# A change to a kernel

A Trainium2 kernel in raw Bass for eight cores. Each change is traced through the code before it is run; then its result is given, and at the end why.

## The inputs

From the reference program:

~~~python
D_MODEL = 1024
BATCH = 4
SEQ = 8192
DEPTH = 1
MLA_HEADS = 8
MLA_Q_LORA = 256
MLA_KV_LORA = 128
MLA_NOPE = 64
MLA_ROPE = 32
MLA_V = 64
SWA_HEADS = 8
SWA_KV_HEADS = 2
SWA_HEAD_DIM = 64
WINDOW = 128
BLOCK = 128
REL_BUCKETS = 32
REL_MAX_DIST = 128
ROPE_THETA = 10000.0
EPS = 1e-6
MLA_WIDTH = MLA_HEADS * MLA_V
SWA_WIDTH = SWA_HEADS * SWA_HEAD_DIM
MIX_WIDTH = MLA_WIDTH + SWA_WIDTH
IN_SPLITS = (MLA_Q_LORA, MLA_KV_LORA, MLA_ROPE,
             SWA_HEADS * SWA_HEAD_DIM, SWA_KV_HEADS * SWA_HEAD_DIM, SWA_KV_HEADS * SWA_HEAD_DIM,
             MIX_WIDTH)
IN_WIDTH = sum(IN_SPLITS)
def setup_inputs(seed: int = 0) -> dict:
    key = jax.random.key(seed)
    ks = jax.random.split(key, 16)
    f32 = jnp.float32
    x = jax.random.normal(ks[0], (BATCH, SEQ, D_MODEL), f32)
    offset = jax.random.randint(ks[1], (BATCH, 1), 0, 1024, dtype=jnp.int32)
    positions = (offset + jnp.arange(SEQ, dtype=jnp.int32)[None, :]).astype(jnp.int32)
    norm_gain = 1.0 + 0.05 * jax.random.normal(ks[2], (DEPTH, D_MODEL), f32)
    w_in = jax.random.normal(ks[3], (DEPTH, D_MODEL, IN_WIDTH), f32) * D_MODEL ** -0.5
    q_a_norm = 1.0 + 0.05 * jax.random.normal(ks[4], (DEPTH, MLA_Q_LORA), f32)
    w_q_b = jax.random.normal(ks[5], (DEPTH, MLA_Q_LORA, MLA_HEADS * (MLA_NOPE + MLA_ROPE)), f32) * MLA_Q_LORA ** -0.5
    kv_a_norm = 1.0 + 0.05 * jax.random.normal(ks[6], (DEPTH, MLA_KV_LORA), f32)
    w_kv_b = jax.random.normal(ks[7], (DEPTH, MLA_KV_LORA, MLA_HEADS * (MLA_NOPE + MLA_V)), f32) * MLA_KV_LORA ** -0.5
    sinks = jax.random.normal(ks[8], (DEPTH, SWA_HEADS), f32)
    rel_bias = 0.5 * jax.random.normal(ks[9], (REL_BUCKETS, SWA_HEADS), f32)
    w_out = jax.random.normal(ks[10], (DEPTH, MIX_WIDTH, D_MODEL), f32) * MIX_WIDTH ** -0.5
    final_norm = 1.0 + 0.05 * jax.random.normal(ks[11], (D_MODEL,), f32)
    return {"x": x, "positions": positions, "norm_gain": norm_gain, "w_in": w_in,
            "q_a_norm": q_a_norm, "w_q_b": w_q_b, "kv_a_norm": kv_a_norm, "w_kv_b": w_kv_b,
            "sinks": sinks, "rel_bias": rel_bias, "w_out": w_out, "final_norm": final_norm}
~~~

## The kernel

This version passes the check below. Parts that the changes do not touch are left out, as marked.

~~~python
import math
from contextlib import ExitStack
import numpy as np
import concourse.bass as bass
import concourse.mybir as mybir
from concourse.bass_utils import run_bass_kernel_spmd
F32 = mybir.dt.float32
BF16 = mybir.dt.bfloat16
I32 = mybir.dt.int32
AF = mybir.ActivationFunctionType
ALU = mybir.AluOpType
D_MODEL = 1024
# ... lines 13 to 17 left out
SBUF_END = 229376
# ... lines 19 to 25 left out
    def wait_ge(self, sem, v):
        if v > self.passed.get(sem.name, 0):
            self.passed[sem.name] = v
            self.e.wait_ge(sem, v)
def t5_thresholds():
    n = np.arange(0, 512)
    nf = np.maximum(n, 1).astype(np.float32)
    large = 16 + (np.log(nf / np.float32(16)) / np.float32(math.log(128 / 16)) * np.float32(16)).astype(np.int32)
    large = np.minimum(large, 31)
    b = np.where(n < 16, n, large)
    return [int(np.min(n[b >= k])) for k in range(1, 32)]
def step_plan(NSL):
    NT = 2 * NSL
    out = []
    seq = [0]
    def put(t, *entry):
        seq[0] += 1
        out.append((t, seq[0], entry))
    put(-60, "sq", 0, 0), put(-60, "sq", 0, 1), put(-60, "sq", 0, 2), put(-60, "sq", 0, 3)
    put(-40, "ss", 0), put(-39, "rs", 0)
    for kc in range(8):
# ... lines 47 to 49 left out
    base0 = 0.0
    for j in range(NSL + 1):
        a, o = 2 * j, 2 * j + 1
        groups = []
        if j < NSL:
            base = [("kv", a), ("kr", a), ("ks", a)]
# ... lines 56 to 58 left out
            for h in range(8):
# ... lines 60 to 62 left out
                if h in (3, 5, 7):
                    base += [("qs", j, h // 2)]
            costs = [{"kvss": 1, "qss": 2, "qh": 2}.get(b[0], 8) for b in base]
            tot, acc = sum(costs), 0
            for b, c in zip(base, costs):
                groups.append((acc / tot, b, c))
                acc += c
            if a + 2 < NT:
# ... lines 71 to 78 stand in the diff
            for n in range(8):
                f0 = 0.04 + 0.90 * n / 8
                groups.append((f0, ("sc", j - 1, n // 2, n % 2, 0), 1))
                groups.append((f0 + 0.02, ("sc", j - 1, n // 2, n % 2, 1), 1))
                groups.append((f0 + 0.13, ("pv", j - 1, n // 2, n % 2), 2))
        groups.sort(key=lambda g: g[0])
        L = sum(g[2] for g in groups)
        acc = base0
# ... lines 87 to 91 left out
        for b, t in done.items():
            if b[0] == "kvss":
                put(t + 8, "kvn", b[1])
            elif b[0] == "qss":
                put(t + 8, "qn", b[1])
            elif b[0] == "gate":
                put(t + 9, "sg", b[1], b[2])
            elif b[0] == "pv":
                put(t + 3, "yr", b[1], b[2], b[3])
                put(t + 10, "y", b[1], b[2], b[3])
            elif b[0] == "ss":
                put(t + 1, "rs", b[1])
# ... lines 104 to 111 stand in the diff
                put(base0 + (0.60 + 0.04 * k) * L, "sq", o + 2, k)
            t0 = max(base0 + 0.74 * L, done[("ss", a + 2)] + 9)
            for kc in range(8):
                put(t0 + 3 * kc, "h", a + 2, kc)
            t0 = max(t0 + 25, done[("ss", o + 2)] + 9)
            for kc in range(8):
                put(t0 + 3 * kc, "h", o + 2, kc)
        base0 = acc
# ... lines 120 to 127 left out
    for pos, en in enumerate(plan):
        if en[0] in GROUPS:
# ... lines 130 to 144 left out
def build(S):
    NSL = S // 1024
    NT = 2 * NSL
    TO = NSL * 512
    NB = max(1, NT // 4)
    SCALE = float((64 + 32) ** -0.5)
    nc = bass.Bass("TRN2", target_bir_lowering=False)
    def din(name, shape, dt=F32):
# ... lines 153 to 165 stand in the diff
    w3g_in = din("w3g", [128, 8 * 1024])
# ... lines 167 to 174 stand in the diff
    g_dram = nc.dram_tensor("g_spill", [NSL, 128, 8, 512], BF16, kind="Internal").ap()
    kr_dram = nc.dram_tensor("kr_spill", [32, S], BF16, kind="Internal").ap()
    tab_dram = nc.dram_tensor("tab_spill", [NT, 64, 512], F32, kind="Internal").ap()
    uid = [0]
    def SB(name, shape, dt, off):
        assert off % 32 == 0, (name, off)
        nb = int(np.prod(shape[1:])) * (2 if dt == BF16 else 4)
        assert SBUF_BASE <= off and off + nb <= SBUF_END, (name, off, nb)
        uid[0] += 1
        return nc.alloc_sbuf_tensor_at("%s_%d" % (name, uid[0]), list(shape), dt, offset=off)
    class Arena:
# ... lines 186 to 188 left out
        def get(self, name, shape, dt):
            nb = int(np.prod(shape[1:])) * (2 if dt == BF16 else 4)
            nb = (nb + 31) // 32 * 32
            t = SB(name, shape, dt, self.p)
            self.p += nb
            assert self.p <= self.end, (name, self.p, self.end)
            return t
    with ExitStack() as st:
        PSX = [st.enter_context(nc.psum_tensor("psx%d" % i, [128, 1024], F32)) for i in range(4)]
        def bank(i):
            return PSX[i // 2][:, (i % 2) * 512:(i % 2) * 512 + 512]
# ... lines 200 to 215 stand in the diff
        WKV = ca.get("wkv", [128, 1024], BF16)
        KVN = ca.get("kvn", [128, S], BF16)
        A0 = ca.p
        XT = [ca.get("xt%d" % i, [128, 8, 512], F32) for i in range(2)]
# ... lines 220 to 222 left out
        WA = ca.get("wa", [128, 8, 448], BF16)
        W2 = ca.get("w2", [128, 8, 256], BF16)
        WQ = ca.get("wq", [128, 2, 1024], BF16)
        B0 = ca.p
        W3Q = ca.get("w3q", [128, 8, 512], BF16)
        W3G = ca.get("w3g", [128, 8, 1024], BF16)
# ... lines 229 to 235 stand in the diff
        EB = ca.get("eb", [128, 2, 8, 128], F32)
        tmp_off = ca.p
# ... lines 238 to 240 left out
        GT = [ca.get("gt%d" % i, [128, 512], F32) for i in range(2)]
        YS = ca.get("ys", [128, 4, 128], BF16)
        RS = ca.get("rs", [128, 512], F32)
        TABO = ca.get("tabo", [128, 512], F32)
        TABX = ca.get("tabx", [128, 512], F32)
        T2 = ca.get("t2", [32, 512], F32)
        SQ2 = ca.get("sq2", [128, 2, 512], BF16)
        RS2 = ca.get("rs2", [128, 512], F32)
# ... lines 249 to 251 left out
        POSF = ta.get("posf", [128, 512], F32)
        ANG = ta.get("ang", [128, 512], F32)
        KI = ta.get("ki", [128, 512], I32)
        KF = ta.get("kf", [128, 512], F32)
        COS = ta.get("cos", [128, 512], F32)
        SIN = ta.get("sin", [128, 512], F32)
# ... lines 258 to 272 stand in the diff
        pa = Arena(A0, B0)
        KT = [pa.get("kt%d" % i, [128, S], BF16) for i in range(2)]
        VP = pa.get("vp", [128, S // 128, 3, 64], BF16)
        PT = [pa.get("pt%d" % i, [128, 2, 512], BF16) for i in range(3)]
        QR = [pa.get("qr%d" % i, [128, 2, 512], BF16) for i in range(4)]
        pb = Arena(B0, SBUF_END)
        YT = pb.get("yt", [128, 4, TO], BF16)
        WO = pb.get("wo", [128, 8, 1024], BF16)
# ... lines 281 to 285 left out
        JNK = pb.get("jnk", [128, 1024], BF16)
        RC = pb.get("rc", [128, 512], F32)
        s_cin = sem("const_loaded")
        s_const = sem("pool_const_made")
        s_wa = sem("wa_loaded")
        s_w2 = sem("w2_loaded")
        s_w3q = sem("w3q_loaded")
        s_w3g = sem("w3g_loaded")
# ... lines 294 to 300 stand in the diff
        s_tabo = sem("own_table_loaded")
        s_tabx = sem("other_table_loaded")
        s_esk = sem("exp_sinks_made")
        s_gqs = sem("query_gain_made")
# ... lines 305 to 310 stand in the diff
        s_rs = sem("rs_made")
        s_h = sem("h_piece_made")
# ... lines 313 to 317 left out
        s_vs1 = sem("vs_ones_set")
# ... lines 319 to 327 left out
        s_vp1 = sem("vp_ones_made")
        s_ql = [sem("q%d_loaded" % i) for i in range(4)]
        s_gl = [sem("g%d_loaded" % i) for i in range(2)]
        s_xo = [sem("xo%d_loaded" % i) for i in range(2)]
# ... lines 332 to 348 left out
        for en in plan:
# ... lines 350 to 357 left out
        for en in plan:
# ... lines 359 to 362 left out
        def bank_of(*en):
            return bank(where[en][0])
        def filled(*en):
            return gi[en] + 1
# ... lines 367 to 426 left out
        def op_read(b, hf):
            return of[("op", b // 4, b % 4, hf)] + 1
# ... lines 429 to 446 stand in the diff
                    e.dma_start(out=tab_dram[4 * b + g, 0:32, :], in_=COS[32 * g:32 * g + 32, :]).then_inc(s_tabst[b], 16)
                    e.dma_start(out=tab_dram[4 * b + g, 32:64, :], in_=SIN[32 * g:32 * g + 32, :]).then_inc(s_tabst[b], 16)
# ... lines 449 to 462 left out
            for en in plan:
                k = en[0]
                if k == "h" and en[2] == 7 and en[1] + 2 < NT:
                    n = en[1] + 2
                    q.wait_ge(s_h, hidx[en] + 1)
                    e.dma_start(out=XT[n % 2][:].rearrange("p k t -> p (k t)"), in_=xt_in[n]).then_inc(s_x[n % 2], 16)
# ... lines 469 to 538 left out
        def pe_prog(e):
# ... lines 540 to 546 left out
            for en in plan:
# ... lines 548 to 601 left out
                elif k == "pv":
# ... lines 603 to 606 left out
                    q.wait_ge(s_vs1, 3 if j < 2 else 4)
                    for t in range(2):
# ... lines 609 to 618 stand in the diff
            def filler(en):
                if en[0] != "op":
                    b = bank(6 + ff[en] % 2) if en[1] < 3 else bank(7)
                    q.wait_ge(s_fr, ff[en] - (1 if en[1] < 3 else 0))
                if en[0] == "kn":
                    p, t = en[1], en[2]
                    q.wait_ge(s_wkv, 16)
                    e.matmul(b, lhsT=WKV[:, 128 * p:128 * p + 128], rhs=KVN[:, t * 512:(t + 1) * 512], start=True, stop=True).then_inc(s_ff, 1)
# ... lines 627 to 633 left out
                else:
# ... lines 635 to 638 left out
                    if j < NSL - 1:
                        q.wait_ge(s_rr, of[en[:4]])
                        q.wait_ge(s_fr, ff[("v", 2, NT - 1)] + 1)
# ... lines 642 to 667 left out
            for k in range(NS):
# ... lines 669 to 676 left out
                q.wait_ge(s_vp1, 2)
# ... lines 678 to 689 left out
        def act_prog(e):
            q = Eng(e)
            def sins(b):
# ... lines 693 to 712 stand in the diff
                    n = en[1]
                    q.wait_ge(s_fill, filled("ss", n))
                    if n >= 1:
                        q.wait_ge(s_h, 8 * n)
                    e.activation(out=RS[:], in_=bank_of("ss", n), func=AF.Ln, bias=EPSC[:, 0:1], scale=1.0 / D_MODEL).then_inc(free_sem("ss", n), 1)
                    q.wait_ge(free_sem("ss", n), freed("ss", n))
                    e.activation(out=RS[:], in_=RS[:], func=AF.Exp, scale=-0.5).then_inc(s_rs, 1)
                elif k == "rope":
                    sins(en[1])
                elif k in ("kv", "ql"):
                    i = en[2] if k == "ql" else 0
                    q.wait_ge(s_fill, filled(*en))
                    c = sq2cnt[en]
                    prev = [p_ for p_ in gi if p_[0] in ("kvss", "qss") and gi[p_] < gi[en]]
                    if prev:
                        q.wait_ge(s_fill, filled(*prev[-1]))
                    e.activation(out=SQ2[:, i, :], in_=bank_of(*en), func=AF.Square).then_inc(s_sq2, 1)
                elif k in ("kvss", "qss"):
                    r = rs2idx[en]
                    q.wait_ge(s_fill, filled(*en))
# ... lines 733 to 736 left out
                    e.activation(out=RS2[:], in_=bank_of(*en), func=AF.Ln, bias=EPSC[:, 0:1], scale=1.0 / (128 if k == "kvss" else 256)).then_inc(free_sem(*en), 1)
                    q.wait_ge(free_sem(*en), freed(*en))
                    e.activation(out=RS2[:], in_=RS2[:], func=AF.Exp, scale=-0.5).then_inc(s_rs2, 1)
# ... lines 740 to 745 left out
                elif k == "gate":
# ... lines 747 to 755 left out
                    T = GT[c % 2]
                    e.activation(out=T[:], in_=bank_of(*en), func=AF.Exp, scale=-1.0).then_inc(s_gact, 1)
                    q.wait_ge(s_gact, 3 * c + 1)
                    e.activation(out=T[:], in_=T[:], func=AF.Ln, bias=ONEC[:, 0:1]).then_inc(s_gact, 1)
                    q.wait_ge(s_gact, 3 * c + 2)
                    e.activation(out=T[:], in_=T[:], func=AF.Exp, scale=-1.0).then_inc(s_gact, 1)
                elif k == "sc":
                    j, i, g, t = en[1:]
                    c = 2 * (8 * j + 2 * i + g) + t
                    q.wait_ge(s_fill, filled(*en))
# ... lines 766 to 770 left out
                    e.activation(out=PX[c % 2][:], in_=bank_of(*en), func=AF.Exp).then_inc(free_sem(*en), 1)
                elif k == "yr":
# ... lines 773 to 775 left out
                    q.wait_ge(s_srow, c + 1)
                    e.activation(out=RCS[r, :], in_=RCS[r, :], func=AF.Ln).then_inc(s_srln, 1)
# ... lines 778 to 787 stand in the diff
                r = b % 2
                if b >= 2:
# ... lines 790 to 794 left out
                e.activation(out=SS4[:, r, 1:2], in_=SS4[:, r, 0:1], func=AF.Ln, bias=EPSC[:, 0:1], scale=1.0 / D_MODEL).then_inc(s_oss, 1)
                q.wait_ge(s_oss, 3 * b + 2)
                e.activation(out=SS4[:, r, 2:3], in_=SS4[:, r, 1:2], func=AF.Exp, scale=-0.5).then_inc(s_oss, 1)
            q.wait_ge(s_fill, max(filled("qh", NSL - 1, 7), filled("vs", NT - 1), filled("ql", NSL - 1, 1)))
            for k in range(NS):
# ... lines 800 to 805 left out
                e.activation(out=PT[k % 3][:, :, 0:w], in_=PSX[k % 2][:].rearrange("p (a b) -> p a b", a=2)[:, :, 0:w], func=AF.Exp).then_inc(s_exp, 1)
# ... lines 807 to 812 left out
        def dve_prog(e):
# ... lines 814 to 827 stand in the diff
                e.tensor_copy(out=KF[:], in_=KI[:]).then_inc(s_rope, 1)
                q.wait_ge(s_rope, n + 4)
                e.scalar_tensor_tensor(out=ANG[:], in0=KF[:], scalar=-C1, in1=ANG[:], op0=ALU.mult, op1=ALU.add).then_inc(s_rope, 1)
                q.wait_ge(s_rope, n + 5)
                e.scalar_tensor_tensor(out=ANG[:], in0=KF[:], scalar=-C2, in1=ANG[:], op0=ALU.mult, op1=ALU.add).then_inc(s_rope, 1)
                q.wait_ge(s_rope, n + 6)
                e.tensor_scalar(out=KF[:], in0=ANG[:], scalar1=math.pi, scalar2=-TWO_PI, op0=ALU.is_gt, op1=ALU.mult).then_inc(s_rope, 1)
                q.wait_ge(s_rope, n + 7)
                e.tensor_tensor(out=ANG[:], in0=ANG[:], in1=KF[:], op=ALU.add).then_inc(s_rope, 1)
                q.wait_ge(s_rope, n + 8)
                e.tensor_scalar(out=KF[:], in0=ANG[:], scalar1=-math.pi, scalar2=TWO_PI, op0=ALU.is_lt, op1=ALU.mult).then_inc(s_rope, 1)
                q.wait_ge(s_rope, n + 9)
                e.tensor_tensor(out=ANG[:], in0=ANG[:], in1=KF[:], op=ALU.add).then_inc(s_rope, 1)
                q.wait_ge(s_rope, n + 10)
                e.tensor_scalar(out=ANG[:], in0=ANG[:], scalar1=3.14159, scalar2=-3.14159, op0=ALU.min, op1=ALU.max).then_inc(s_rope, 1)
                q.wait_ge(s_rope, n + 11)
                e.tensor_scalar(out=KF[:], in0=ANG[:], scalar1=-1.0, scalar2=None, op0=ALU.mult).then_inc(s_rope, 1)
                q.wait_ge(s_rope, n + 12)
                e.tensor_tensor(out=KF[:], in0=KF[:], in1=ANG[:], op=ALU.max).then_inc(s_rope, 1)
            rope(0)
            e.memset(TABO[0:64, :], 1.0)
            for en in plan:
# ... lines 850 to 856 stand in the diff
                        if n >= 4:
                            q.wait_ge(s_fill, filled("gate", n // 2 - 2, 3))
                            q.wait_ge(s_fill, filled("qs", n // 2 - 2, 3))
                    else:
                        H = HX
                        if n >= 3:
                            q.wait_ge(s_fill, filled("vs", n - 2))
                            q.wait_ge(s_fill, filled("ks", n - 2))
# ... lines 865 to 870 stand in the diff
                    if n % 2 == 0:
                        T = TABO
                        q.wait_ge(s_tabo, 16 * (n // 2 + 1))
                    else:
                        T = TABX
# ... lines 876 to 879 left out
                    e.tensor_tensor(out=TABX[0:32, :], in0=b[64:96, :], in1=T[64:96, :], op=ALU.mult).then_inc(s_kr1, 1)
                    e.tensor_tensor(out=T2[:], in0=b[96:128, :], in1=T[96:128, :], op=ALU.mult).then_inc(free_sem(*en), 1)
# ... lines 882 to 885 left out
                elif k == "ks":
                    n = en[1]
                    j = n // 2
                    q.wait_ge(s_fill, filled(*en))
                    if j >= 2:
                        q.wait_ge(s_fill, filled("sc", j - 2, 3, 1, 1))
                    e.tensor_copy(out=KS[j % 2][:, (n % 2) * 512:(n % 2) * 512 + 512], in_=bank_of(*en)).then_inc(free_sem(*en), 1)
                elif k == "vs":
                    n = en[1]
                    j = n // 2
                    q.wait_ge(s_fill, filled(*en))
                    if j >= 2:
# ... lines 898 to 904 stand in the diff
                                  in_=bank_of(*en).rearrange("p (w g d) -> p w g d", w=4, g=2)).then_inc(free_sem(*en), 1)
# ... lines 906 to 912 stand in the diff
                    q.wait_ge(s_rs2, rs2idx[("qss", j)])
                    q.wait_ge(s_gqs, 1)
                    if j >= 1:
                        q.wait_ge(s_fill, filled("qh", j - 1, 7))
                    for i in range(2):
                        e.scalar_tensor_tensor(out=QN[:, i, :], in0=bank_of("ql", j, i), scalar=GQS[:, i:i + 1], in1=RS2[:],
                                               op0=ALU.mult, op1=ALU.mult).then_inc(free_sem("ql", j, i), 1)
                elif k == "qh":
                    j, h = en[1], en[2]
                    q.wait_ge(s_fill, filled(*en))
# ... lines 923 to 925 left out
                    e.tensor_tensor(out=QST[:, h, :], in0=bank_of(*en), in1=TABO[:], op=ALU.mult).then_inc(free_sem(*en), 1)
                elif k == "sg":
                    j, gt = en[1], en[2]
# ... lines 929 to 935 stand in the diff
                    e.tensor_tensor(out=SG[j % 2][:, gt, :], in0=bank_of(*ge), in1=GT[c % 2][:], op=ALU.mult).then_inc(free_sem(*ge), 1)
                elif k == "pv":
# ... lines 938 to 940 left out
                    q.wait_ge(s_fill, filled(*en))
                    q.wait_ge(s_esk, 1)
# ... lines 943 to 949 left out
                    e.tensor_tensor(out=RCS[r, :].rearrange("p (a b) -> p a b", a=4), in0=bank_of(*en)[r, :].rearrange("p (a b) -> p a b", a=4),
                                    in1=ESK[r, 4 * g:4 * g + 4].unsqueeze(2).to_broadcast([64, 4, 128]), op=ALU.add).then_inc(s_srow, 1)
                elif k == "y":
# ... lines 953 to 960 left out
                    e.tensor_tensor(out=YS[ro, :, :], in0=bank_of(*pe_)[ro, :].rearrange("p (a b) -> p a b", a=4),
                                    in1=RCS[r, :].rearrange("p (a b) -> p a b", a=4), op=ALU.mult).then_inc(free_sem(*pe_), 1)
# ... lines 963 to 1010 left out
            for k in range(NS):
# ... lines 1012 to 1023 left out
                if s == 4 * j + 3:
# ... lines 1025 to 1031 left out
                    e.tensor_tensor(out=YT[vr, p, j * 512:(j + 1) * 512], in0=acc[vr, :], in1=RC[sr, :], op=ALU.mult).then_inc(s_yn, 1)
# ... lines 1033 to 1040 left out
        def pool_prog(e):
# ... lines 1042 to 1046 left out
            e.memset(ONES[:], 1.0).then_inc(s_const, 1)
            e.memset(VS[0][:, :, 1, :], 1.0).then_inc(s_vs1, 1)
            e.memset(VS[1][:, :, 1, :], 1.0).then_inc(s_vs1, 1)
            e.dma_start(out=W2[:].rearrange("p k c -> p (k c)"), in_=w2_in).then_inc(s_w2, 16)
            e.dma_start(out=W3Q[:].rearrange("p k c -> p (k c)"), in_=w3q_in).then_inc(s_w3q, 16)
# ... lines 1052 to 1096 stand in the diff
            for b in range(NB):
                q.wait_ge(s_tabst[b], 128)
            for en in plan:
                if en[0] == "sc":
# ... lines 1101 to 1103 left out
                    if c >= 4:
                        pc = c // 2 - 2
                        q.wait_ge(s_fill, filled("pv", pc // 8, pc % 8 // 2, pc % 2))
                    e.tensor_tensor(out=PS[c % 4][:], in0=PX[c % 2][:], in1=EB[:, t, 4 * g:4 * g + 4, :].rearrange("p a b -> p (a b)"),
                                    op=ALU.mult).then_inc(s_pp, 1)
            q.wait_ge(s_qd, 16 * NSL)
# ... lines 1110 to 1116 stand in the diff
            for b in range(8):
                q.wait_ge(s_free[b], uses[b])
# ... lines 1119 to 1129 left out
def prep_inputs(inputs, B, S):
    NSL = S // 1024
    NT = S // 512
    x = np.asarray(inputs["x"], np.float32)
    pos = np.asarray(inputs["positions"], np.int32)
# ... lines 1135 to 1139 left out
    wa = kmajor(np.concatenate([w_in[:, 256:384], kr, kr[:, 16:32], kr[:, 0:16], w_in[:, 928:1056], w_in[:, 1056:1184]], axis=1))
    w2 = kmajor(w_in[:, 0:256])
# ... lines 1142 to 1145 left out
    w3q = kmajor(w_in[:, 416 + swa_order])
    w3g = kmajor(np.concatenate([w_in[:, 1184:1184 + 512], w_in[:, 1184 + 512 + swa_order]], axis=1))
    wqb = np.asarray(inputs["w_q_b"], np.float32)[0]
# ... lines 1149 to 1152 left out
    wq = kmajor(wqb[:, np.array(cols)])
    wkvb = np.asarray(inputs["w_kv_b"], np.float32)[0].reshape(128, 8, 128)
# ... lines 1155 to 1173 stand in the diff
        xb = np.zeros((S, D_MODEL), np.float32)
        pt = np.zeros((S,), np.int32)
        xo = np.zeros((NSL * 512, D_MODEL), np.float32)
        for j in range(NSL):
            for k, blk in enumerate(token_blocks(j, p)):
                r = j * 1024 + k * 128
                if blk >= 0:
                    xb[r:r + 128] = x[b, blk * 128:(blk + 1) * 128]
# ... lines 1182 to 1194 stand in the diff
    NSL = S // 1024
    out = np.zeros((B, S, D_MODEL), np.float32)
    for c in range(2 * B):
        b, p = c // 2, c % 2
        oc = np.asarray(results[c]["out"])
# ... lines 1200 to 1212 left out
~~~

## The check

Each version is built for the chip and then run in the instruction-level simulator with its race detector on. The run must end, and the outputs must be finite and agree with the reference within bounds. A version can fail by a data race, a semaphore race, a deadlock, NaN or inf, wrong values, a read of memory that it has not written, or a refusal by the build. The simulator fills memory that was never written with NaN and refuses most reads of bytes that still belong to an earlier tile.

## Change 1, to the kernel above

~~~diff
--- before.py
+++ after.py
@@ -71,8 +71,8 @@
                 groups.append((0.5, ("ss", a + 2), 8))
                 groups.append((0.86, ("ss", o + 2), 8))
         if j == 0:
-            for k in range(8):
-                groups.append((0.15 + 0.1 * k, ("eb", k), 6))
+            for k in range(4):
+                groups.append((0.80 + 0.05 * k, ("eb", k), 24))
         if j >= 1:
             for n in range(8):
                 groups.append((0.01 + 0.065 * n if n < 4 else (0.30 + (0.10 if j < NSL else 0.16) * (n - 4)), ("gate", j - 1, (n + 4) % 8), 8))
@@ -104,8 +104,9 @@
         if j == 0:
             for kc in range(8):
                 put(done[("ss", 1)] + 8 + kc, "h", 1, kc)
+            put(base0 + 50, "ind", 0), put(base0 + 55, "ind", 1)
             for b in range(1, max(1, NT // 4)):
-                put(base0 + 20 + 20 * b, "rope", b)
+                put(base0 + 10 + 30 * b, "rope", b)
         if j < NSL and a + 2 < NT:
             for k in range(4):
                 put(base0 + (0.28 + 0.04 * k) * L, "sq", a + 2, k)
@@ -153,13 +154,9 @@
         return nc.dram_tensor(name, list(shape), dt, kind="ExternalInput").ap()
     xt_in = din("xt", [NT, 128, 4096])
     x_own = din("x_own", [TO, D_MODEL])
-    pos_in = din("pos", [NT, 512], I32)
-    pos_bias = din("pos_bias", [1, 256], I32)
-    valid_in = din("valid", [128, 1])
-    consts_in = din("consts", [128, 8])
-    g1_in = din("g1", [128, 8])
-    gq_in = din("gq", [128, 2])
-    gk_in = din("gk", [128, 1])
+    pos_in = din("pos", [NB, 128, 512], I32)
+    cpack_in = din("cpack", [128, 48])
+    ipack_in = din("ipack", [128, 288], I32)
     wa_in = din("wa", [128, 8 * 448])
     w2_in = din("w2", [128, 8 * 256])
     w3q_in = din("w3q", [128, 8 * 512])
@@ -167,8 +164,6 @@
     wq_in = din("wq", [128, 2 * 1024])
     wkv_in = din("wkv", [128, 1024])
     wo_in = din("wo", [128, 8 * 1024])
-    sinks_in = din("sinks", [1, 8])
-    rbp_in = din("rbp", [33, 8])
     fg_in = din("fg", [1, D_MODEL])
     out_d = nc.dram_tensor("out", [TO, D_MODEL], F32, kind="ExternalOutput").ap()
     q_dram = nc.dram_tensor("q_spill", [NSL, 128, 8, 512], BF16, kind="Internal").ap()
@@ -200,16 +195,15 @@
         def sem(name):
             return st.enter_context(nc.semaphore(name))
         ca = Arena(SBUF_BASE, SBUF_END)
-        CONSTS = ca.get("consts", [128, 8], F32)
-        G1 = ca.get("g1", [128, 8], F32)
-        GQ = ca.get("gq", [128, 2], F32)
+        CPACK = ca.get("cpack", [128, 48], F32)
+        FREQ, SIGN, THR = CPACK[:, 0:1], CPACK[:, 1:2], CPACK[:, 2:3]
+        G1, GQ, GK, VALID = CPACK[:, 8:16], CPACK[:, 16:18], CPACK[:, 18:19], CPACK[:, 19:20]
+        SINKS, RBA, RBB = CPACK[:, 24:32], CPACK[:, 32:40], CPACK[:, 40:48]
         GQS = ca.get("gqs", [128, 2], F32)
-        GK = ca.get("gk", [128, 1], F32)
         EPSC = ca.get("eps", [128, 1], F32)
         PIH = ca.get("pih", [128, 1], F32)
         ONEC = ca.get("onec", [128, 1], F32)
         ESK = ca.get("esk", [128, 8], F32)
-        VALID = ca.get("valid", [128, 1], F32)
         SS4 = ca.get("ss4", [128, 2, 4], F32)
         ONES = ca.get("ones", [128, 128], BF16)
         TRI = ca.get("tri", [128, 128], BF16)
@@ -229,7 +223,7 @@
         HO = [ca.get("ho%d" % i, [128, 8, 512], BF16) for i in range(2)]
         sg_off = ca.p
         SG = [ca.get("sg%d" % i, [128, 8, 512], BF16) for i in range(2)]
-        IND = [SB("ind%d" % i, [96, 32, 128], BF16, sg_off + i * 8192) for i in range(2)]
+        IND = [SB("ind%d" % i, [128, 32, 128], BF16, sg_off + i * 8192) for i in range(2)]
         QS = [ca.get("qs%d" % i, [128, 4, 512], BF16) for i in range(2)]
         KS = [ca.get("ks%d" % i, [128, 1024], BF16) for i in range(2)]
         VS = [ca.get("vs%d" % i, [128, 8, 3, 64], BF16) for i in range(2)]
@@ -258,15 +252,11 @@
         POSI = SB("posi", [128, NB, 512], I32, sg_off - 8192)
         ea = Arena(ca.p, SBUF_END)
         pb_off = ea.p
-        PB = ea.get("pb", [96, 256], I32)
-        PBF = ea.get("pbf", [96, 256], F32)
-        PQT = ea.get("pqt", [96, 128], F32)
-        RBA = ea.get("rba", [96, 8], F32)
-        RBB = ea.get("rbb", [96, 8], F32)
-        RHI = ea.get("rhi", [96, 8], BF16)
-        RMI = ea.get("rmi", [96, 8], BF16)
-        RLO = ea.get("rlo", [96, 8], BF16)
-        D96 = ea.get("d96", [96, 8], BF16)
+        IPACK = ea.get("ipack", [128, 288], I32)
+        PBF = ea.get("pbf", [128, 288], F32)
+        PQT = ea.get("pqt", [128, 32], F32)
+        RBD = ea.get("rbd", [128, 8], F32)
+        DSP = ea.get("dsp", [128, 3, 8], BF16)
         TI = ea.get("ti", [128, 128], I32)
         TF = ea.get("tf", [128, 128], F32)
         TM = [SB("tm%d" % t, [128, 128], F32, pb_off + t * 512) for t in range(2)]
@@ -294,7 +284,8 @@
         s_wq = sem("wq_loaded")
         s_wkv = sem("wkv_loaded")
         s_wo = sem("wo_loaded")
-        s_posi = sem("positions_loaded")
+        s_posi = [sem("positions%d_loaded" % b) for b in range(NB)]
+        s_cpk = sem("const_pack_loaded")
         s_rope = sem("rope_angle_step")
         s_sin = sem("rope_sin_made")
         s_tabst = [sem("table%d_stored" % b) for b in range(NB)]
@@ -305,6 +296,7 @@
         s_ind = sem("bucket_indicator_made")
         s_ebm = sem("bias_factor_masked")
         s_x = [sem("xt%d_loaded" % i) for i in range(2)]
+        s_x0 = [sem("first_tile_part%d_loaded" % i) for i in range(4)]
         s_fill = sem("group_in_psum")
         s_free = [sem("bank%d_read" % b) for b in range(8)]
         s_sq = sem("x_squared")
@@ -429,18 +421,14 @@
         NOB = 4 * NSL
         def sync_prog(e):
             q = Eng(e)
-            for (t, src) in ((CONSTS, consts_in), (G1, g1_in), (GQ, gq_in), (GK, gk_in), (VALID, valid_in)):
-                e.dma_start(out=t[:], in_=src).then_inc(s_cin, 16)
-            for b in range(NB):
-                for g in range(4):
-                    e.dma_start(out=POSI[32 * g:32 * g + 32, b, :], in_=pos_in[4 * b + g:4 * b + g + 1, :].partition_broadcast(32)).then_inc(s_posi, 16)
-            e.dma_start(out=XT[0][:].rearrange("p k t -> p (k t)"), in_=xt_in[0]).then_inc(s_x[0], 16)
-            e.dma_start(out=ESK[:], in_=sinks_in.partition_broadcast(128)).then_inc(s_cin, 16)
-            e.dma_start(out=PB[:], in_=pos_bias.partition_broadcast(96)).then_inc(s_cin, 16)
-            for g in range(3):
-                e.dma_start(out=RBA[32 * g:32 * g + 32, :], in_=rbp_in[1:33, :]).then_inc(s_cin, 16)
-                e.dma_start(out=RBB[32 * g:32 * g + 32, :], in_=rbp_in[0:32, :]).then_inc(s_cin, 16)
+            e.dma_start(out=POSI[:, 0, :], in_=pos_in[0]).then_inc(s_posi[0], 16)
+            e.dma_start(out=CPACK[:], in_=cpack_in).then_inc(s_cpk, 16)
+            for i in range(4):
+                e.dma_start(out=XT[0][:, 2 * i:2 * i + 2, :].rearrange("p k t -> p (k t)"), in_=xt_in[0][:, 1024 * i:1024 * i + 1024]).then_inc(s_x0[i], 16)
+            e.dma_start(out=IPACK[:], in_=ipack_in).then_inc(s_cin, 16)
             e.dma_start(out=XT[1][:].rearrange("p k t -> p (k t)"), in_=xt_in[1]).then_inc(s_x[1], 16)
+            for b in range(1, NB):
+                e.dma_start(out=POSI[:, b, :], in_=pos_in[b]).then_inc(s_posi[b], 16)
             def store_tables(b):
                 q.wait_ge(s_sin, 2 * b + 2)
                 for g in range(4):
@@ -609,10 +597,15 @@
                         q.wait_ge(s_pp, c + t + 1)
                         m = e.matmul(bank_of(*en), lhsT=VS[j % 2][:, (1 - t) * 4 + i, g:g + 2, :], rhs=PS[(c + t) % 4][:], start=(t == 0), stop=(t == 1))
                 else:
-                    b = en[1]
-                    q.wait_ge(s_ind, b + 1)
-                    for i in range(32):
-                        m = e.matmul(bank_of(*en)[:, i * 8:(i + 1) * 8], lhsT=IND[b % 2][:, i, :], rhs=D96[:], start=True, stop=True)
+                    t = en[1] // 2
+                    q.wait_ge(s_ind, t + 1)
+                    q.wait_ge(s_const, 9)
+                    for r in range(2):
+                        lo = 32 * (2 * (en[1] % 2) + r)
+                        for i in range(32):
+                            for part in range(3):
+                                m = e.matmul(bank_of(*en)[:, (32 * r + i) * 8:(32 * r + i) * 8 + 8], lhsT=IND[t][lo:lo + 32, i, :], rhs=DSP[lo:lo + 32, part, :],
+                                             start=(part == 0), stop=(part == 2))
                 m.then_inc(s_fill, 1)
             for b in range(8):
                 q.wait_ge(s_free[b], uses[b])
@@ -693,20 +686,22 @@
                 q.wait_ge(s_rope, 13 * b + 12)
                 if b >= 1:
                     q.wait_ge(s_tabst[b - 1], 128)
-                e.activation(out=SIN[:], in_=ANG[:], func=AF.Sin, scale=CONSTS[:, 1:2]).then_inc(s_sin, 1)
+                e.activation(out=SIN[:], in_=ANG[:], func=AF.Sin, scale=SIGN).then_inc(s_sin, 1)
                 q.wait_ge(s_rope, 13 * b + 13)
                 e.activation(out=COS[:], in_=KF[:], func=AF.Sin, scale=-1.0, bias=PIH[:, 0:1]).then_inc(s_sin, 1)
-            q.wait_ge(s_cin, 16 * 13)
+            q.wait_ge(s_cpk, 16)
             q.wait_ge(s_const, 1)
             sins(0)
-            e.activation(out=ESK[:], in_=ESK[:], func=AF.Exp).then_inc(s_esk, 1)
-            e.activation(out=GQS[:], in_=GQ[:], func=AF.Copy, scale=SCALE).then_inc(s_gqs, 1)
+            e.activation(out=ESK[:], in_=SINKS, func=AF.Exp).then_inc(s_esk, 1)
+            e.activation(out=GQS[:], in_=GQ, func=AF.Copy, scale=SCALE).then_inc(s_gqs, 1)
             for en in plan:
                 k = en[0]
                 if k == "sq":
                     n, i = en[1], en[2]
-                    q.wait_ge(s_x[n % 2], 16 * (n // 2 + 1))
-                    if n >= 1:
+                    if n == 0:
+                        q.wait_ge(s_x0[i], 16)
+                    else:
+                        q.wait_ge(s_x[n % 2], 16 * ((n + 1) // 2))
                         q.wait_ge(s_fill, filled("ss", n - 1))
                     e.activation(out=SQ[:, 2 * i:2 * i + 2, :], in_=XT[n % 2][:, 2 * i:2 * i + 2, :], func=AF.Square).then_inc(s_sq, 1)
                 elif k == "rs":
@@ -778,10 +773,9 @@
                     q.wait_ge(s_srln, c + 1)
                     e.activation(out=RCS[r, :], in_=RCS[r, :], func=AF.Exp, scale=-1.0).then_inc(s_srec, 1)
                 elif k == "eb":
-                    b = en[1]
-                    t, q0 = b // 4, (b % 4) * 32
+                    t, q0 = en[1] // 2, (en[1] % 2) * 64
                     q.wait_ge(s_fill, filled(*en))
-                    e.activation(out=EB[:, t, :, q0:q0 + 32].rearrange("p h q -> p q h"), in_=bank_of(*en)[:, 0:256].rearrange("p (q h) -> p q h", h=8),
+                    e.activation(out=EB[:, t, :, q0:q0 + 64].rearrange("p h q -> p q h"), in_=bank_of(*en).rearrange("p (q h) -> p q h", h=8),
                                  func=AF.Exp).then_inc(free_sem(*en), 1)
             def out_norm(b):
                 q.wait_ge(s_rr, op_read(b, 1))
@@ -814,14 +808,13 @@
             q = Eng(e)
             def rope(b):
                 n = 13 * b
-                if b == 0:
-                    q.wait_ge(s_posi, 64 * NB)
-                    q.wait_ge(s_cin, 16 * 13)
-                else:
+                q.wait_ge(s_posi[b], 16)
+                q.wait_ge(s_cpk, 16)
+                if b >= 1:
                     q.wait_ge(s_sin, 2 * b)
                 e.tensor_copy(out=POSF[:], in_=POSI[:, b, :]).then_inc(s_rope, 1)
                 q.wait_ge(s_rope, n + 1)
-                e.tensor_scalar(out=ANG[:], in0=POSF[:], scalar1=CONSTS[:, 0:1], scalar2=None, op0=ALU.mult).then_inc(s_rope, 1)
+                e.tensor_scalar(out=ANG[:], in0=POSF[:], scalar1=FREQ, scalar2=None, op0=ALU.mult).then_inc(s_rope, 1)
                 q.wait_ge(s_rope, n + 2)
                 e.tensor_scalar(out=KI[:], in0=ANG[:], scalar1=1.0 / TWO_PI, scalar2=None, op0=ALU.mult).then_inc(s_rope, 1)
                 q.wait_ge(s_rope, n + 3)
@@ -850,7 +843,10 @@
                 k = en[0]
                 if k == "h":
                     n, kc = en[1], en[2]
-                    q.wait_ge(s_x[n % 2], 16 * (n // 2 + 1))
+                    if n == 0:
+                        q.wait_ge(s_x0[kc // 2], 16)
+                    else:
+                        q.wait_ge(s_x[n % 2], 16 * ((n + 1) // 2))
                     q.wait_ge(s_rs, n + 1)
                     if n % 2 == 0:
                         H = HO[n // 2 % 2]
@@ -865,6 +861,11 @@
                     e.scalar_tensor_tensor(out=H[:, kc, :], in0=XT[n % 2][:, kc, :], scalar=G1[:, kc:kc + 1], in1=RS[:], op0=ALU.mult, op1=ALU.mult).then_inc(s_h, 1)
                 elif k == "rope":
                     rope(en[1])
+                elif k == "ind":
+                    t = en[1]
+                    q.wait_ge(s_const, 4)
+                    e.tensor_tensor(out=IND[t][:], in0=PQT[:].unsqueeze(2).to_broadcast([128, 32, 128]),
+                                    in1=PBF[:, 32 + t * 128:160 + t * 128].unsqueeze(1).to_broadcast([128, 32, 128]), op=ALU.is_ge).then_inc(s_ind, 1)
                 elif k == "kr":
                     n = en[1]
                     q.wait_ge(s_fill, filled(*en))
@@ -898,7 +899,7 @@
                         q.wait_ge(s_fill, filled("pv", j - 2, 3, 1))
                     q.wait_ge(s_vs1, 2)
                     if n == 1:
-                        e.tensor_scalar(out=VS[0][:, 4, 1, :], in0=ONES[:, 0:64], scalar1=VALID[:, 0:1], scalar2=None, op0=ALU.mult).then_inc(s_vs1, 1)
+                        e.tensor_scalar(out=VS[0][:, 4, 1, :], in0=ONES[:, 0:64], scalar1=VALID, scalar2=None, op0=ALU.mult).then_inc(s_vs1, 1)
                     if n == 5:
                         e.memset(VS[0][:, 4, 1, :], 1.0).then_inc(s_vs1, 1)
                     e.tensor_copy(out=VS[j % 2][:, (n % 2) * 4:(n % 2) * 4 + 4, 0::2, :],
@@ -906,7 +907,7 @@
                 elif k == "kvn":
                     n = en[1]
                     q.wait_ge(s_rs2, rs2idx[("kvss", n)])
-                    e.scalar_tensor_tensor(out=KVN[:, n * 512:(n + 1) * 512], in0=bank_of("kv", n), scalar=GK[:, 0:1], in1=RS2[:],
+                    e.scalar_tensor_tensor(out=KVN[:, n * 512:(n + 1) * 512], in0=bank_of("kv", n), scalar=GK, in1=RS2[:],
                                            op0=ALU.mult, op1=ALU.mult).then_inc(free_sem("kv", n), 1)
                 elif k == "qn":
                     j = en[1]
@@ -929,7 +930,7 @@
                     c = 8 * j + (gt + 4) % 8
                     q.wait_ge(s_gact, 3 * c + 3)
                     if j == 0:
-                        q.wait_ge(s_fill, filled("eb", 7))
+                        q.wait_ge(s_fill, filled("eb", 3))
                     if j >= 2:
                         q.wait_ge(s_gd[j % 2], 16 * (j // 2))
                     ge = ("gate", j, gt)
@@ -1052,45 +1053,32 @@
             e.dma_start(out=WQ[:].rearrange("p k c -> p (k c)"), in_=wq_in).then_inc(s_wq, 16)
             e.dma_start(out=W3G[:].rearrange("p k c -> p (k c)"), in_=w3g_in).then_inc(s_w3g, 16)
             e.dma_start(out=WKV[:], in_=wkv_in).then_inc(s_wkv, 16)
-            q.wait_ge(s_cin, 16 * 13)
-            e.tensor_copy(out=PBF[:], in_=PB[:]).then_inc(s_const, 1)
-            e.tensor_tensor(out=RBA[:], in0=RBA[:], in1=RBB[:], op=ALU.subtract).then_inc(s_const, 1)
+            q.wait_ge(s_cpk, 16)
+            q.wait_ge(s_cin, 16)
+            e.tensor_copy(out=PBF[:], in_=IPACK[:]).then_inc(s_const, 1)
+            e.tensor_tensor(out=RBD[:], in0=RBA, in1=RBB, op=ALU.subtract).then_inc(s_const, 1)
             q.wait_ge(s_const, 3)
-            e.tensor_scalar(out=PQT[:], in0=PBF[:, 128:256], scalar1=CONSTS[0:96, 2:3], scalar2=None, op0=ALU.subtract).then_inc(s_const, 1)
-            e.tensor_copy(out=RHI[:], in_=RBA[:]).then_inc(s_const, 1)
+            e.tensor_scalar(out=PQT[:], in0=PBF[:, 0:32], scalar1=THR, scalar2=None, op0=ALU.subtract).then_inc(s_const, 1)
+            e.tensor_copy(out=DSP[:, 0, :], in_=RBD[:]).then_inc(s_const, 1)
             q.wait_ge(s_const, 5)
-            e.tensor_tensor(out=RBA[:], in0=RBA[:], in1=RHI[:], op=ALU.subtract).then_inc(s_const, 1)
+            e.tensor_tensor(out=RBD[:], in0=RBD[:], in1=DSP[:, 0, :], op=ALU.subtract).then_inc(s_const, 1)
             q.wait_ge(s_const, 6)
-            e.tensor_copy(out=RMI[:], in_=RBA[:]).then_inc(s_const, 1)
+            e.tensor_copy(out=DSP[:, 1, :], in_=RBD[:]).then_inc(s_const, 1)
             q.wait_ge(s_const, 7)
-            e.tensor_tensor(out=RBA[:], in0=RBA[:], in1=RMI[:], op=ALU.subtract).then_inc(s_const, 1)
+            e.tensor_tensor(out=RBD[:], in0=RBD[:], in1=DSP[:, 1, :], op=ALU.subtract).then_inc(s_const, 1)
             q.wait_ge(s_const, 8)
-            e.tensor_copy(out=RLO[:], in_=RBA[:]).then_inc(s_const, 1)
-            q.wait_ge(s_const, 9)
-            e.tensor_copy(out=D96[0:32, :], in_=RHI[0:32, :]).then_inc(s_const, 1)
+            e.tensor_copy(out=DSP[:, 2, :], in_=RBD[:]).then_inc(s_const, 1)
+            e.iota(TI[:], pattern=[[1, 128]], base=0, channel_multiplier=-1).then_inc(s_const, 1)
             q.wait_ge(s_const, 10)
-            e.tensor_copy(out=D96[32:64, :], in_=RMI[32:64, :]).then_inc(s_const, 1)
+            e.tensor_copy(out=TF[:], in_=TI[:]).then_inc(s_const, 1)
             q.wait_ge(s_const, 11)
-            e.tensor_copy(out=D96[64:96, :], in_=RLO[64:96, :]).then_inc(s_const, 1)
-            q.wait_ge(s_const, 12)
-            for b in range(8):
-                t, q0 = b // 4, (b % 4) * 32
-                if b >= 2:
-                    q.wait_ge(s_fill, filled("eb", b - 2))
-                for i in range(32):
-                    m = e.tensor_scalar(out=IND[b % 2][:, i, :], in0=PBF[:, t * 128:(t + 1) * 128], scalar1=PQT[:, q0 + i:q0 + i + 1], scalar2=None,
-                                        op0=ALU.is_le)
-                m.then_inc(s_ind, 1)
-            e.iota(TI[:], pattern=[[1, 128]], base=0, channel_multiplier=-1).then_inc(s_const, 1)
-            q.wait_ge(s_const, 13)
-            e.tensor_copy(out=TF[:], in_=TI[:]).then_inc(s_const, 1)
-            q.wait_ge(s_const, 14)
             e.tensor_scalar(out=TRI[:], in0=TF[:], scalar1=0.0, scalar2=None, op0=ALU.is_ge).then_inc(s_const, 1)
             e.tensor_scalar(out=TM[0][:], in0=TF[:], scalar1=0.0, scalar2=None, op0=ALU.is_lt).then_inc(s_const, 1)
             e.tensor_scalar(out=TM[1][:], in0=TF[:], scalar1=0.0, scalar2=None, op0=ALU.is_ge).then_inc(s_const, 1)
-            q.wait_ge(s_const, 17)
+            q.wait_ge(s_const, 14)
+            q.wait_ge(s_ind, 2)
             for t in range(2):
-                for b in range(4 * t, 4 * t + 4):
+                for b in range(2 * t, 2 * t + 2):
                     q.wait_ge(free_sem("eb", b), freed("eb", b))
                 e.tensor_tensor(out=EB[:, t, :, :], in0=EB[:, t, :, :], in1=TM[t][:].unsqueeze(1).to_broadcast([128, 8, 128]), op=ALU.mult).then_inc(s_ebm, 1)
             q.wait_ge(s_ebm, 2)
@@ -1110,7 +1098,7 @@
             q.wait_ge(s_fill, max(filled("vs", NT - 1), filled("ks", NT - 1), filled("ss", NT - 1)))
             e.memset(VP[:, :, 1, :], 1.0).then_inc(s_vp1, 1)
             q.wait_ge(s_vp1, 1)
-            e.tensor_scalar(out=VP[:, 4, 1, :], in0=ONES[:, 0:64], scalar1=VALID[:, 0:1], scalar2=None, op0=ALU.mult).then_inc(s_vp1, 1)
+            e.tensor_scalar(out=VP[:, 4, 1, :], in0=ONES[:, 0:64], scalar1=VALID, scalar2=None, op0=ALU.mult).then_inc(s_vp1, 1)
             q.wait_ge(s_fill, NG)
             for i in range(2):
                 q.wait_ge(s_gd[i], 16 * (NSL // 2))
@@ -1155,19 +1143,20 @@
     wkv = np.ascontiguousarray(np.concatenate([wkvb[:, :, 0:64].reshape(128, 512), wkvb[:, :, 64:128].reshape(128, 512)], axis=1))
     wo = np.asarray(inputs["w_out"], np.float32)[0]
     wo = kmajor(np.concatenate([wo[0:512], wo[512 + swa_order]], axis=0))
-    g1 = np.ascontiguousarray(np.asarray(inputs["norm_gain"], np.float32)[0].reshape(8, 128).T)
-    gq = np.ascontiguousarray(np.asarray(inputs["q_a_norm"], np.float32)[0].reshape(2, 128).T)
-    gk = np.ascontiguousarray(np.asarray(inputs["kv_a_norm"], np.float32)[0].reshape(128, 1))
-    sinks = np.ascontiguousarray(np.asarray(inputs["sinks"], np.float32)[0].reshape(1, 8))
     rb = np.asarray(inputs["rel_bias"], np.float32)
-    rbp = np.ascontiguousarray(np.concatenate([np.zeros((1, 8), np.float32), rb], axis=0))
+    rbp = np.concatenate([np.zeros((1, 8), np.float32), rb], axis=0)
     fg = np.ascontiguousarray(np.asarray(inputs["final_norm"], np.float32).reshape(1, D_MODEL))
-    consts = np.zeros((128, 8), np.float32)
+    consts = np.zeros((128, 48), np.float32)
     pidx = np.arange(128)
     consts[:, 0] = (10000.0 ** (-((pidx % 16).astype(np.float64)) / 16.0)).astype(np.float32)
     consts[:, 1] = np.where((pidx % 32) < 16, -1.0, 1.0)
-    thr = np.array([-2.0e9] + t5_thresholds(), np.float32)
-    consts[0:96, 2] = np.tile(thr, 3)
+    consts[:, 2] = np.tile(np.array([-2.0e9] + t5_thresholds(), np.float32), 4)
+    consts[:, 8:16] = np.asarray(inputs["norm_gain"], np.float32)[0].reshape(8, 128).T
+    consts[:, 16:18] = np.asarray(inputs["q_a_norm"], np.float32)[0].reshape(2, 128).T
+    consts[:, 18] = np.asarray(inputs["kv_a_norm"], np.float32)[0]
+    consts[:, 24:32] = np.asarray(inputs["sinks"], np.float32)[0][None, :]
+    consts[:, 32:40] = np.tile(rbp[1:33], (4, 1))
+    consts[:, 40:48] = np.tile(rbp[0:32], (4, 1))
     in_maps = []
     for c in range(2 * B):
         b, p = c // 2, c % 2
@@ -1182,13 +1171,16 @@
                     pt[r:r + 128] = pos[b, blk * 128:(blk + 1) * 128]
             xo[j * 512:(j + 1) * 512] = xb[j * 1024:j * 1024 + 512]
         xt = np.ascontiguousarray(xb.reshape(NT, 512, 8, 128).transpose(0, 3, 2, 1).reshape(NT, 128, 4096))
-        valid = np.ones((128, 1), np.float32) * (1.0 if p == 1 else 0.0)
+        cpack = consts.copy()
+        cpack[:, 19] = 1.0 if p == 1 else 0.0
         w0 = (2 + p - 1) * 128
+        ipack = np.zeros((128, 288), np.int32)
+        ipack[:, 0:32] = np.repeat(pos[b, w0 + 128:w0 + 256].reshape(4, 32), 32, axis=0)
+        ipack[:, 32:288] = pos[b, w0:w0 + 256][None, :]
+        pos_rows = np.repeat(pt.reshape(NT // 4, 4, 512), 32, axis=1)
         in_maps.append({
-            "xt": xt, "x_own": xo, "pos": np.ascontiguousarray(pt.reshape(NT, 512)),
-            "pos_bias": np.ascontiguousarray(pos[b:b + 1, w0:w0 + 256]), "valid": valid, "consts": consts,
-            "g1": g1, "gq": gq, "gk": gk, "wa": wa, "w2": w2, "w3q": w3q, "w3g": w3g, "wq": wq, "wkv": wkv, "wo": wo,
-            "sinks": sinks, "rbp": rbp, "fg": fg,
+            "xt": xt, "x_own": xo, "pos": np.ascontiguousarray(pos_rows), "cpack": cpack, "ipack": ipack,
+            "wa": wa, "w2": w2, "w3q": w3q, "w3g": w3g, "wq": wq, "wkv": wkv, "wo": wo, "fg": fg,
         })
     return in_maps
 def assemble(results, B, S):
~~~

### Trace

**Step 1. Hunks in order.**
- Plan: eight "eb" groups (cost 6, fractions 0.15 to 0.85) become four (cost 24, fractions 0.80 to 0.95). "ind" entries go in at 50 and 55, and "rope" b moves to 10 + 30b.
- Inputs: small inputs merge into `cpack` [128,48] and `ipack` [128,288]; `pos` becomes [NB,128,512].
- SBUF: CPACK and its views; IND becomes [128,32,128]; the `ea` arena is redone (IPACK, PBF, PQT, RBD, DSP).
- Semaphores: `s_posi` per table, `s_cpk`, `s_x0` per quarter of tile 0.
- SP queue: new loads.
- PE "eb": K=32 matmuls, three parts per 8-column output.
- ACT: waits, SINKS source, `s_x` counts, "eb" of 64 queries.
- DVE: rope waits, "h" waits, "ind", VALID and GK views, the "sg" wait.
- Pool: constants renumbered, indicators removed.
- Host: packing.

**Step 2. Tile counts.** Tile 0 now signals `s_x0[i]`. For n=1, `16 * ((n + 1) // 2)` is 16, the first XT[1] load. For n=2 it is 16, the first reload of XT[0]; n=3 gives 32; n=15 gives 128, the eighth load of XT[1]. Each count matches its load.

**Step 3. Pool constants.** ONES 1, PBF 2, RBD 3, PQT 4, DSP part 0 5, RBD 6, part 1 7, RBD 8, part 2 9, iota 10, TF 11, TRI and TM 12 to 14. DVE "ind" waits for 4, so PBF and PQT are made. PE waits for 9, so all three parts are made. Could DSP part 0 supply count 4 ahead of PQT? Each Q7 core does its share of PQT before its share of the next instruction, and completion needs all eight cores (the Trainium skill, "GPSIMD Engine Reference"), so PQT completes no later.

**Step 4. Memory overlays.** TM covers bytes 0 to 1023 from `pb_off`; IPACK covers 0 to 1151. IPACK's only reader is the PBF copy, count 2, and `q.wait_ge(s_const, 3)` precedes TM. IND[i] is 32·128·2 = 8192 bytes and lies exactly over SG[i]. DVE writes SG only after `filled("eb", 3)`, the last PE read of IND. POSI with NB=4 is 8192 bytes over HO[1]; rope 3 at 100 comes before "h" 2, which is at 0.74L or later.

**Step 5. Values of the bias.** Partition 32r+k holds threshold k and queries 32r to 32r+31, by `np.repeat(... .reshape(4, 32), 32, axis=0)`. PE group 1 uses lo = 64 and 96, hence queries 64 to 127, and ACT writes q0 = 64. Output columns are (32r+i)·8, up to 511, one full bank. `is_ge` with swapped operands equals the former `is_le`. The three-part chain finishes before the next start flag, so no open sum is lost.

**Step 6. Row tiles.** Do r=0 and r=1 collide? They use different 32-row tiles and write one bank. The Trainium skill ("PSUM — Partial Sum Buffer") says different row tiles may not write one bank at the same time and that software must order them. At the change of r the last r=0 and first r=1 matmuls have no semaphore between them. This is a possible fault on the chip; whether the check's detector covers it is not shown by any printed line.

**Step 7. What the plan hunk does to unmoved entries.** The "eb" groups also set L and the times of other groups. PE and ACT both walk the plan in its order, so the positions of "sq", "ss" and "rs" for tile 2 need checking.

For j=0 the base costs are about: kv, kr, ks, vs at 8 and kvss at 1, for two tiles: 66. Two ql: 16. qss: 2. Eight qh: 16. Four qs: 32. Sum T about 132, perhaps 140 with another "ss". Lines 56 to 62 are partly left out, so T stays a symbol.

Before the change: eb total 48, two "ss" 16, L = T + 64, about 196. "sq" (2,k) stands at (0.28 + 0.04k)L: 55, 63, 71, 78. "ss" 2 has fraction 0.5, after half the base (66) and the four eb at 0.15 to 0.45 (24), so it begins near 90. All four squares come first.

After: eb total 96, L = T + 112, about 244. "sq" (2,k) stands at 68, 78, 88, 98. No eb group has a fraction below 0.5, so "ss" 2 begins near T/2 = 66, at most one base group later (74), and ends by about 82. The order is reversed.

**Step 8. Does the reversal block?** `put(t + 1, "rs", b[1])` puts "rs" 2 at about 67 to 83. ACT's "rs" runs `q.wait_ge(s_fill, filled("ss", n))` with n=2. In ACT's order "sq" (2,3) at 98 stands after it, and "sq" (2,2) at 88 as well.

"ss" 2 sums the squares of all eight chunks, and SQ[:, 6:8, :] is written only by "sq" (2,3). PE's wait for `s_sq` is in left-out lines. If it is there, PE waits for ACT's later "sq" while ACT waits in "rs" 2 for PE's "ss" 2. Neither can advance. Without that wait the version before the change would have read SQ unordered, and it passes the detector.

**Step 9. How firm are the numbers?** The cycle needs "rs" 2 before the last square: T/2 + 8 + 8 + 1 < 0.40(T + 112), thus T below about 278. The kinds in the base give nowhere near that. Lines 87 to 91, which assign times, are left out, but `acc = base0`, `L = sum(...)` and `base0 = acc` show a running sum of costs. For the old plan the same reckoning gives the safe order, which agrees with its passing.

**Step 10. Remaining places.** "ss" 3 at 0.86 now follows eb 0 and 1: 0.86·132 + 8 + 48 = about 170, against "sq" (3,3) at 0.72·244 = 176, which is tight too. `ea` shrinks by 224 bytes and `ca` grows by 32; the `pb` total cannot be formed. CPACK's readers on ACT, DVE and Pool each wait for `s_cpk`.

**Step 11. Weighing.** The row-tile overlap in step 6 is possible but later: the eb groups stand at 0.80 and beyond. The cycle between PE's "ss" 2 and ACT's "rs" 2 arises on every schedule, because each engine's order is fixed, and it is met in the first slice. The forecast is a hang there. The remaining doubt is the left-out time assignment.

Verdict before the run: it deadlocks (chance of passing: 13 in 100).

### Result

The version deadlocked.

~~~text
DeadlockException: Deadlock detected!
simulate(): machine quiescent with 5 timeline(s) still parked — deadlock:
  Core 0: PE waits for ACT, ACT waits for PE.
  Core 0: PE is stuck at I-274 (EventSemaphore, just before kernel.py:547): x_squared (Sem141) is 10 and must be >= 12. ACT I-11231 (Activation, kernel.py:706) would add 1, but comes 5 instructions after I-11226, where ACT is stuck; 53 more instructions would add to it.
  Core 0: ACT is stuck at I-11226 (EventSemaphore, just before kernel.py:712): group_in_psum (Sem132) is 12 and must be >= 13. PE I-282 (Matmult, kernel.py:547) would add 1, but comes 8 instructions after I-274, where PE is stuck; 463 more instructions would add to it.
  Core 0: DVE is stuck at I-16524 (EventSemaphore, just before kernel.py:893): group_in_psum (Sem132) is 12 and must be >= 14. PE I-282 (Matmult, kernel.py:547) would add 1, but comes 8 instructions after I-274, where PE is stuck; 463 more instructions would add to it.
  Core 0: PL is stuck at I-19092 (EventSemaphore, just before kernel.py:1083): bank2_read (Sem135) is 2 and must be >= 4. ACT I-11238 (Activation, kernel.py:740) would add 1, but comes 12 instructions after I-11226, where ACT is stuck; 58 more instructions would add to it.
  Core 0: SP is stuck at I-19488 (EventSemaphore, just before kernel.py:435): rope_sin_made (Sem115) is 6 and must be >= 8. ACT I-11241 (Activation, kernel.py:689) would add 1, but comes 15 instructions after I-11226, where ACT is stuck; 1 more instruction would add to it.
~~~

## Trying a fix

Steps 7 and 8 found it: PE needs x_squared 12 for "ss" 2 and has 10, while ACT stands in "rs" 2 at group_in_psum 13, ahead of "sq" (2,2) and (2,3). Squares timed by L must also be bounded by their sum's time; the "sq" line for o + 2 likewise.

~~~diff
--- before.py
+++ after.py
@@ -110,6 +110,6 @@
         if j < NSL and a + 2 < NT:
             for k in range(4):
-                put(base0 + (0.28 + 0.04 * k) * L, "sq", a + 2, k)
-                put(base0 + (0.60 + 0.04 * k) * L, "sq", o + 2, k)
+                put(min(base0 + (0.28 + 0.04 * k) * L, done[("ss", a + 2)] - 16 + 2 * k), "sq", a + 2, k)
+                put(min(base0 + (0.60 + 0.04 * k) * L, done[("ss", o + 2)] - 16 + 2 * k), "sq", o + 2, k)
             t0 = max(base0 + 0.74 * L, done[("ss", a + 2)] + 9)
             for kc in range(8):
~~~

The last square now stands ten units before its sum's done time, and a sum costs eight, so all four precede "ss" and "rs". Later slices likely keep their order through min. New risks are a square placed ahead of something its wait for the previous "ss" needs, and faults hidden so far: bank reuse around the longer "eb" groups, or the row tiles of step 6. These leave moderate doubt. Chance of passing: 72 in 100.

The patched version failed with a data race.

~~~text
PsumBankConflict: PSUM bank conflict (core 0): PE WRITE(psx1) and the earlier PE WRITE(psx1) both use PSUM bank 2, partitions 0-31, and nothing orders them: the earlier instruction is PE instruction #276 and engine PE is only synchronized with PE instructions through #132. PSUM collision: two Tensor Engine matmuls from different row tiles (stationary operands at SBUF partitions 0 and 32, tiling mode 32x128) write the same PSUM bank quadrant (partitions 0-127 and 0-127) without ordering. The PE array runs different row tiles of one tiling mode concurrently; on trn2 this is NRT error 1004 (PSUM_COLLISION) at 4 or more fp32 columns per matmul and silently wrong sums at 1-2 columns. Order the two with a semaphore wait, or put them on different banks. (neuron-cc's scheduler fences such pairs, in a pass concourse does not run; Tile serializes the accesses to each PSUM bank.)
[cut]
~~~

### A second try, on top of the first

The deadlock is gone: PE ran past "ss" 2 and a fault that it hid now shows, the one step 6 named. The message's stationary operands at SBUF partitions 0 and 32 are the halves r=0 and r=1 of "eb" 0, since `lo = 32 * (2 * (en[1] % 2) + r)` gives 0 and 32. Both write `bank_of(*en)`, here bank 2, on partitions 0-127 at different columns. PE is synchronised with itself only through #132 and the earlier write is #276. "eb" 1 and 3 have it at 64 and 96, "eb" 2 again at 0 and 32. The change's K=32 row tiles set it off. One increment on the last matmul of r=0 and a PE wait before r=1 suffice, since matmuls complete in order; separate banks would alter the bank plan. The message is cut after this report.

~~~diff
--- before.py
+++ after.py
@@ -295,4 +295,5 @@
         s_gqs = sem("query_gain_made")
         s_ind = sem("bucket_indicator_made")
+        s_ebh = sem("bias_half_summed")
         s_ebm = sem("bias_factor_masked")
         s_x = [sem("xt%d_loaded" % i) for i in range(2)]
@@ -603,4 +604,7 @@
                     for r in range(2):
                         lo = 32 * (2 * (en[1] % 2) + r)
+                        if r == 1:
+                            m.then_inc(s_ebh, 1)
+                            q.wait_ge(s_ebh, en[1] + 1)
                         for i in range(32):
                             for part in range(3):
~~~

At r == 1, m is the last matmul of r=0, which had no increment; the second half's last still signals s_fill. The four groups run in order 0 to 3, so counts 1 to 4 match, and PE waits only on its own issued work, so no cycle arises. One more semaphore is needed. Bank reuse between groups likely stays ordered by the free counts. A fault further on, in the later plan or the overlaid buffers, remains the main doubt. Chance of passing: 77 in 100.

The patched version passed the check.

The run confirms that the program ends and that the detector accepts both orders; it was not run on a chip. The wait cures the row-tile fault. It gives up only the overlap of the two halves within an "eb" group. That the reported pair was in "eb" 0 is inferred, since "eb" 2 uses the same partitions. The bound on the "sq" line for `o + 2` was not tested alone, and bank reuse between groups rests on left-out lines. The lines that set `done` are left out too; that the squares now stand early enough rests on the runs, in which the deadlock no longer appears.

## Why change 1 failed

Two rules decide the case. The first is in the code: each engine follows plan order, so every producer must precede, on its engine, the wait that depends on it through another engine. Before the change this held only by arithmetic: with eight small "eb" groups spread over the slice, four of them delayed "ss" 2 past its last square. The change moved all "eb" groups behind "ss" 2 and raised their total cost from 48 to 96, so "ss" 2 came earlier while the squares, placed at fractions of L, came later. A chip would hang too, since the waits are unsatisfiable.

The second is in the Trainium skill ("PSUM — Partial Sum Buffer"): two TensorE writes from different row tiles of one tiling mode into one bank and quadrant need an order from software; in this kernel they do even at different columns. Before the change each "eb" matmul took all 96 partitions of `IND` and `D96` from partition 0, so a group had one row position. Splitting the queries over `lo` brought in the second. Each of these matmuls writes eight fp32 columns, so by the message two that overlap on a chip raise the collision error; silently wrong sums belong to one or two columns.

The trace in hindsight. The forecast of a deadlock was right. Steps 7 and 8 decided it: they put the third and fourth squares behind "rs" 2, and the count of 10 bears that out. Step 8 presumed PE's `s_sq` wait in left-out lines, and steps 7 to 9 the time assignment; the message settles the wait and the order, not the exact times. Step 6 also holds. Its open question, whether the check covers row tiles, was answered once the first fault was mended: the detector reports the pair. Step 11 was right that this fault comes later, but it was a certain failure of the check. The near miss that step 10 saw for tile 3 is bounded in the patched version as well. On a chip it is not run.

To carry over. When the costs or fractions of one kind of plan entry change, recompute the times of the entries placed at fractions of the total, and check on each in-order engine that every producer still precedes the wait that depends on it through another engine. When matmuls are split over start partitions, look for two row tiles that write one bank with no wait between them.
